# A change to a kernel

A Trainium2 kernel in Tile. Each change is traced through the code before it is run; then its result is given, and at the end why.

## The inputs

From the reference program:

~~~python
D_MODEL = 1024
BATCH = 1
SEQ = 512
DEPTH = 1
D_MIX = D_MODEL
HEAD_DIM = 64
D_ATTN = D_MIX // 2
N_HEADS = D_ATTN // HEAD_DIM
D_CONV = D_MIX - D_ATTN
D_IN = 3 * D_ATTN + 2 * D_CONV
CONV_WIDTH = 31
DILATED_BRANCHES = ((128, 1), (512, 4), (2048, 16))
ATTN_BLOCK = 128
N_GROUPS = 4
EXPERTS_PER_GROUP = 8
N_EXPERTS = N_GROUPS * EXPERTS_PER_GROUP
TOP_K_INNER = 2
D_EXPERT = D_MODEL // 2
MOE_BLOCK = 256
NORM_EPS = 1e-6
N_MOD = 6
CHUNK = 64
Q_BLOCK = 128
N_META = 16
SB_HEADS = 8
SB_HEAD_DIM = 64
GLA_HEADS = 4
GLA_HEAD_DK = 128
GLA_HEAD_DV = 256
GATE_RANK = 16
GATE_TAU = 16.0
D_FF = 2816
CONV_W = 3
N_BRANCHES = 2
EPS = 1e-6
SB_WIDTH = SB_HEADS * SB_HEAD_DIM
GLA_K_WIDTH = GLA_HEADS * GLA_HEAD_DK
GLA_V_WIDTH = GLA_HEADS * GLA_HEAD_DV
IN_WIDTHS = (SB_WIDTH, SB_WIDTH, SB_WIDTH, GLA_K_WIDTH, GLA_K_WIDTH, GLA_V_WIDTH, GLA_V_WIDTH, GATE_RANK, N_BRANCHES * D_MODEL)
_drawn_inputs = setup_inputs
def setup_inputs(seed=0):
    out = dict(first_inputs(seed))
    for name, value in second_inputs(seed + 1).items():
        if name != "x":
            out[name + "_2"] = value
    return out
def setup_inputs(seed=0):
    import zlib
    import numpy as np
    out = dict(_drawn_inputs(seed))
    spreads = {}
    factors = {'b_mod': 2.709,
     'g_norm1': 5.246,
     'conv_b': 8.0,
     'conv_ln_g': 7.401,
     'conv_ln_b': 7.242,
     'g_norm2': 3.135,
     'b_router_group': 8.0,
     'b_router_expert': 7.546,
     'gla_head_norm_2': 4.907,
     'norm_mix_post_2': 3.483,
     'norm_ffn_pre_2': 3.2,
     'conv_b_2': 5.098,
     'norm_ffn_post_2': 4.93}
    for name, (base, spread) in spreads.items():
        noise = np.random.default_rng([zlib.crc32(name.encode()), seed]).standard_normal(out[name].shape)
        drawn = base * np.exp(spread * noise) if base else spread * noise
        out[name] = __import__('jax').numpy.asarray(drawn.astype(out[name].dtype))
    for name, factor in factors.items():
        out[name] = (out[name] * factor).astype(out[name].dtype)
    return out
~~~

## The kernel

This version passes the check below. Parts that the changes do not touch are left out, as marked.

~~~python
import math
from contextlib import ExitStack
import numpy as np
import concourse.bass as bass
import concourse.tile as tile
import concourse.bacc as bacc
from concourse import mybir
from concourse.bass_utils import run_bass_kernel_spmd
F32 = mybir.dt.float32
F32R = mybir.dt.float32r
I32 = mybir.dt.int32
AF = mybir.ActivationFunctionType
OP = mybir.AluOpType
# ... lines 14 to 16 left out
P = 128
T = 512
D = 1024
KD = D // P
# ... lines 21 to 24 left out
NE = 32
DE = 512
COLS = [
    ("b_mod", 48), ("g_norm1", 8), ("w_router", 8 * 36), ("conv_b", 4), ("conv_ln_g", 4), ("conv_ln_b", 4),
    ("conv_w", 4 * 31), ("g_norm2", 8), ("c", 8),
    ("g_final", 8), ("norm_mix_pre", 8), ("b_gk", 4), ("gla_head_norm", 2),
# ... lines 31 to 37 left out
NCOL1 = COFF["g_final"][0]
# ... lines 39 to 41 left out
def pack_inputs(a):
    f = lambda n: np.asarray(a[n])
    parts = {
# ... lines 45 to 47 left out
        "g_norm2": col(f("g_norm2")), "g_final": col(f("g_final")),
# ... lines 49 to 68 left out
    R = lambda a0, n: range(a0, a0 + n * P, P)
# ... lines 70 to 128 left out
def block2_constants():
# ... lines 130 to 138 left out
    rst = np.ones((P, L), np.float32)
# ... lines 140 to 146 left out
    live = [[t, dt, g] for g, t, dt in gens]
# ... lines 148 to 161 left out
def build(nc, tc, I, out, dbg=None):
    with ExitStack() as ctx:
        _build(ctx, nc, tc, I, out, dbg or {})
def _build(ctx, nc, tc, I, out, dbg):
    mm = nc.tensor.matmul
    transpose = nc.tensor.transpose
    act = nc.scalar.activation
    tt = nc.vector.tensor_tensor
# ... lines 170 to 174 left out
    def flat(t):
        return t.rearrange("p a b -> p (a b)")
# ... lines 177 to 179 left out
    const = ctx.enter_context(tc.tile_pool(name="const", bufs=1))
    X = ExitStack()
    xp = X.enter_context(tc.tile_pool(name="X", bufs=1, side="right"))
# ... lines 183 to 218 left out
                t = ring[0].tile([P, 2048], F32, name="raw", tag="raw", bufs=ring[1])
# ... lines 220 to 264 left out
        mm(ps, lh, rh, start=first, stop=False)
        mm(ps, lh, rl, start=False, stop=False)
        mm(ps, ll, rh, start=False, stop=last)
    H2 = ExitStack()
    h2p = H2.enter_context(tc.tile_pool(name="H2", bufs=1, side="right"))
    A = ExitStack()
    big = A.enter_context(tc.tile_pool(name="A", bufs=1, side="right"))
# ... lines 272 to 274 left out
    def cc(name, i=0, n=1):
        o = COFF[name][0] + i
        return cpk1[:, o:o + n] if o < NCOL1 else cpk2[:, o - NCOL1:o - NCOL1 + n]
    xt2 = [xp.tile([P, 4, L], F32, name=f"x{h}") for h in range(2)]
    hT = [t[:, i, :] for t in xt2 for i in range(4)]
    xT = [t[:, NM:] for t in hT]
    ident = const.tile([P, P], F32, name="ident")
    ones = const.tile([P, P], F32, name="ones")
    nc.vector.memset(ones, 1.0)
# ... lines 284 to 297 left out
    NOV = 2 * T // (CAP + 1)
    raw0 = ctx.enter_context(tc.tile_pool(name="raw0", bufs=2))
    raw1 = ctx.enter_context(tc.tile_pool(name="raw1", bufs=2))
# ... lines 301 to 312 left out
    castp = A.enter_context(tc.tile_pool(name="cast", bufs=1, side="right"))
    A1 = ExitStack()
    early = A1.enter_context(tc.tile_pool(name="A1", bufs=1))
    PA = ExitStack()
    pp = PA.enter_context(tc.tile_pool(name="psumA", bufs=1, space=PSUM))
# ... lines 318 to 322 left out
    for h in range(2):
        mm(pc[:, h, :], ones[0:1, :], c1[:, h * 512:(h + 1) * 512], start=True, stop=True)
    act(crow_h2, flat(pc), AF.Silu)
    ccol = early.tile([P, KD], F32, name="ccol")
    tc.keep_in_program_order(act(ccol, cc("c", 0, KD), AF.Silu))
    ccols = early.tile([P, KD, 32], F32, name="ccols")
    for k in range(KD):
        nc.gpsimd.tensor_scalar(ccols[:, k, :], ones[:, 0:32], ccol[:, k:k + 1], None, OP.mult)
# ... lines 331 to 384 left out
    for before, p in zip([None, *items], [*items, None]):
# ... lines 386 to 417 left out
    nc.gpsimd.tensor_tensor(gfp, cc("g_final", 0, 8), cc("norm_mix_pre", 0, 8), OP.mult)
# ... lines 419 to 423 left out
    def mod_gen():
        crow = crow_h2
        for n, (j, h) in enumerate(mod_order):
# ... lines 427 to 443 left out
            if n == 20:
                crow = flat(u)[:, :D]
# ... lines 446 to 448 left out
            pinned(n < 2, tt(modc[:, c:c + 2], macc[:, c:c + 2], cc("b_mod", c, 2), OP.add))
# ... lines 450 to 454 left out
    def mod_columns():
        for ps, ev, c in rows_of:
# ... lines 457 to 460 left out
            tt(modc[:, c:c + 2], ps[:, 256:260:2], cc("b_mod", c, 2), OP.add)
# ... lines 462 to 464 left out
    for k in range(KD):
# ... lines 466 to 471 left out
        mm(pss[g, :], ones[:, 0:32], sq, start=(k < 4), stop=(k >= 4), skip_group_check=True)
    with tc.high_priority(offset=100):
        ev = big.tile([P, T], F32, name="ev", tag="sq", bufs=2)
        act(ev, pss, AF.Copy)
        mm(pst, ones, ev, start=True, stop=True)
# ... lines 477 to 486 left out
    def normed1(k0):
        next(mod)
        next(mod)
        stt(a1[:, k0:k0 + 2], modc[:, 8 + k0:10 + k0], 1.0, cc("g_norm1", k0, 2), OP.add, OP.mult)
# ... lines 491 to 542 left out
    def conv_gen():
        for m in range(4):
            for j in range(31 if m < 3 else 31 - NPT):
                src = u[:, m, 2 + j:2 + j + T]
                w = cc("conv_w", m * 31 + j)
                if j == 0:
                    ts(y[:, m, :], src, w, cc("conv_b", m), OP.mult, OP.add)
# ... lines 550 to 554 left out
        with tc.high_priority(offset=-300):
# ... lines 556 to 648 left out
    wr = lambda k: cc("w_router", 36 * k, 36)
# ... lines 650 to 653 left out
    nc.gpsimd.tensor_tensor(shr, cc("w_router", 0, KD * 36).rearrange("p (k n) -> p k n", n=36),
# ... lines 655 to 658 left out
    for k in range(KD):
        mm(ps[:, :36], ones, shr[:, k, :], start=(k == 0), stop=False)
    mm(ps[:, :36], ones[0:1, :], brow, start=False, stop=True)
    act(cbc, ps[:, :36], AF.Copy)
    A1.close()
    B = ExitStack()
    raw2 = B.enter_context(tc.tile_pool(name="raw2", bufs=6))
    ws.add_pool(raw2, 6, nmoe - 4)
    a2 = const.tile([P, KD], F32, name="a2")
    stt(a2, modc[:, 32:40], 1.0, cc("g_norm2", 0, 8), OP.add, OP.mult)
# ... lines 669 to 685 left out
    def router(st):
# ... lines 687 to 690 left out
        mm(plg[0][0:64, :], cc("w_router", 36 * m, 64), xs, start=(m == 0), stop=(m == KD - 1), skip_group_check=True)
        mm(plg[1][64:128, :], ones[:, 0:64], sq, start=(m == 0), stop=(m == KD - 1), skip_group_check=True)
# ... lines 693 to 709 left out
    def conv_norm():
        ps = p1("psl")
        for m in range(4):
            mm(ps, ones, y[:, m, :], start=(m == 0), stop=(m == 3))
        yield
        with tc.high_priority(offset=PCN):
# ... lines 716 to 719 left out
        with tc.high_priority(offset=PCN):
            tc.keep_in_program_order(nc.scalar.preload_act_table_set("natural_log_exp_and_others"))
            for m in range(4):
                sq = big.tile([P, T], F32, name="sqc", tag=("sq", "t512")[m % 2], bufs=2)
                act(sq, y[:, m, :], AF.Square)
                mm(ps2, ones, sq, start=(m == 0), stop=(m == 3))
# ... lines 726 to 730 left out
        with tc.high_priority(offset=PCN):
            for m in range(4):
                tt(y[:, m, :], y[:, m, :], r, OP.mult)
                act(y[:, m, :], y[:, m, :], AF.Silu, bias=cc("conv_ln_b", m), scale=cc("conv_ln_g", m))
# ... lines 735 to 737 left out
    def pe_taps():
        ps = p1("pyt")
        for i in range(NPT):
# ... lines 741 to 743 left out
            act(dg[:, i % 2, :], ident, AF.Copy, scale=cc("conv_w", 93 + j))
            mm(ps, dg[:, i % 2, :], u[:, 3, 2 + j:2 + j + T], start=(i == 0), stop=(i == NPT - 1))
        with tc.high_priority(offset=PCN):
            tt(y[:, 3, :], ps, y[:, 3, :], OP.add)
    cn = conv_norm()
    for m in range(6):
        if m == 3:
            pe_taps()
            nc.gpsimd.tensor_copy(flat(u)[:, :D], crow_h2)
# ... lines 753 to 760 left out
    for a in range(2):
        mt = big.tile([P, T], F32, name="mt", tag="t512", bufs=2)[:, :4 * NM].rearrange("p (k t) -> p k t", t=NM)
        act(mt, xt2[a][:, :, 0:NM], AF.Square)
        for k in range(4):
            mm(pm[:, :NM], ones, mt[:, k, :], start=(a == 0 and k == 0), stop=(a == 1 and k == 3))
    act(r1m, pm[:, :NM], AF.Sqrt, bias=epsb, scale=1.0 / D)
    nc.vector.reciprocal(r1m, r1m)
    for k in range(KD):
        nc.gpsimd.tensor_tensor(mnm[:, k, :], hT[k][:, 0:NM], r1m, OP.mult)
        nc.gpsimd.tensor_scalar(mnm[:, k, :], mnm[:, k, :], cc("norm_mix_pre", k), None, OP.mult)
# ... lines 771 to 789 left out
    with tc.high_priority(offset=50):
# ... lines 791 to 799 left out
    A.close()
    raw3 = B.enter_context(tc.tile_pool(name="raw3", bufs=5))
    ws.add_pool(raw3, 5, nmoe)
    M = ExitStack()
    mp = M.enter_context(tc.tile_pool(name="M", bufs=1, side="right"))
    ep = B.enter_context(tc.tile_pool(name="E", bufs=2))
    Q = ExitStack()
    rp = Q.enter_context(tc.tile_pool(name="R", bufs=1))
    lg = rp.tile([P, 4, 36], F32, name="lg")
    tt(lg, plg[:, :, 0:36], r4.to_broadcast([P, 4, 36]), OP.mult)
    PA.close()
    PB = ExitStack()
    pp = PB.enter_context(tc.tile_pool(name="psumB", bufs=1, space=PSUM))
# ... lines 813 to 815 left out
    FB = NPR + 2
    NB = FB + NOV
    sid = mp.tile([P, 2, 4], F32, name="sid")
    tsl = mp.tile([P, NB], F32, name="tsl")
    wsl = mp.tile([P, NB], F32, name="wsl")
# ... lines 821 to 823 left out
    h2h = wide(mp, "h2h", "h2h", F32R)[1]
    h2h = [h2h[:, i] for i in range(4)]
    hs2 = [[ep.tile([P, D], F32, name="h2s", tag="x", bufs=3)] for _ in range(3)]
    hs2.append([ep.tile([P, DE], F32, name="h2s", tag=t, bufs=1) for t in ("hs", "hT")])
    for i in range(4):
        act(h2h[i], h2[i], AF.Copy, scale=r4[:, i])
# ... lines 830 to 843 left out
    def scratch(tag, n, *shape):
        t = (rp if n < DE else ep).tile([P, n], F32, name=tag, tag=tag, bufs=1)[:, :math.prod(shape)]
        names = "abcd"[:len(shape)]
        return t.rearrange(f"p ({' '.join(names)}) -> p {' '.join(names)}", **dict(zip(names[1:], shape[1:])))
# ... lines 848 to 862 left out
    eg, es = scratch("s1", 256, 4, 4, 8), sm(4, 8)
# ... lines 864 to 877 left out
    trr = ep.tile([P, 4, 256], F32R, name="trr", tag="oh", bufs=1)
    trlr, onesr = trr[:, 0, 0:P], trr[:, 0, P:2 * P]
    nc.gpsimd.tensor_copy(trlr, trl)
    nc.gpsimd.tensor_copy(onesr, ones)
    psk = pms("psk")
    mm(psk[:, :P], trlr, flat(ohs), start=True, stop=False)
    for i in range(3):
        mm(psk[:, (i + 1) * NE:P], onesr, ohs[:, i:i + 1, :].to_broadcast([P, 3 - i, NE]), start=False, stop=(i == 2))
    rk = psk[:, :P].rearrange("p (i e) -> p i e", e=NE)
    low_rows(0)
    by_tile = lambda v: v[:, None, :].to_broadcast([P, 4, NE])
    def slots_to(dst, q):
        t = scratch("s1", 256, 2, 4, NE)
        tt(t, oh, q[:, None].to_broadcast([P, 2, 4, NE]), OP.mult)
        nc.vector.reduce_sum(dst, t, axis=AX.X)
    q = sm(4, NE)
    ts(q, rk, CAP - 0.5, 8.0 * T, OP.is_ge, OP.mult)
    tt(q, q, by_tile(e64), OP.add)
    tt(q, q, rk, OP.add)
    slots_to(sid0, q)
    def slots():
        tc.keep_in_program_order(nc.vector.reduce_sum(tot, ohs.bitcast(F32).rearrange("p i e -> p e i"), axis=AX.X))
        cn = pms("pcn")[:, :NE]
        mm(cn, ones, tot, start=True, stop=True)
        key, hot, c1, c2, pos, cap, base, t, d, nb, g = [sm(NE) for _ in range(11)]
        def best(oh, k):
            mx = sm(1)
            red(mx, k, axis=AX.X, op=OP.max)
            ts(oh, k, mx, None, OP.is_equal)
        def trade(oh, place):
            at, to = sm(1), sm(1)
            tt(t, oh, pos, OP.mult)
            nc.vector.reduce_sum(at, t, axis=AX.X)
            ts(at, at, float(place), None, OP.subtract)
            ts(to, at, -1.0, None, OP.mult)
            ts(t, pos, float(place), None, OP.is_equal)
            stt(pos, t, at, pos, OP.mult, OP.add)
            stt(pos, oh, to, pos, OP.mult, OP.add)
        stt(key, cn, float(NE), cand, OP.mult, OP.add)
        best(hot, key)
        stt(key, cn, -float(NE), cand, OP.mult, OP.add)
        stt(key, hot, -1.0e5, key, OP.mult, OP.add)
        best(c1, key)
        stt(key, c1, -1.0e5, key, OP.mult, OP.add)
        best(c2, key)
        copy(pos, iota[:, :NE])
        for oh_, place in ((hot, 2 * NPR), (c1, NE - 2), (c2, NE - 1)):
            trade(oh_, place)
        ts(cap, hot, float(CAP), float(CAP), OP.mult, OP.add)
        tt(t, c1, c2, OP.add)
        stt(cap, t, -float(CAP // 2), cap, OP.mult, OP.add)
        ts(t, pos, 2 * NPR + 0.5, float(CAP), OP.is_ge, OP.mult)
        stt(base, pos, float(CAP), t, OP.mult, OP.add)
        ts(t, pos, NE - 1.5, -float(CAP // 2), OP.is_ge, OP.mult)
        tt(base, base, t, OP.add)
        tt(d, cn, cap, OP.subtract)
        nbc = scratch("hs", DE, NE, 4)
        tt(nbc, bc(d, 4), thr[:, None, :].to_broadcast([P, NE, 4]), OP.is_ge)
        nc.vector.reduce_sum(nb, nbc, axis=AX.X)
        nc.vector.tensor_tensor_scan(cs, ones[:, :NE], nb, 0.0, OP.mult, OP.add)
        tt(g, cs, nb, OP.subtract)
        ts(g, g, 128.0, float(FB * P), OP.mult, OP.add)
        tt(g, g, cap, OP.subtract)
        tt(g, g, base, OP.subtract)
        tt(q, rk, by_tile(cap), OP.is_ge)
        tt(q, q, by_tile(g), OP.mult)
        tt(q, q, by_tile(base), OP.add)
        tt(q, q, rk, OP.add)
        slots_to(sid, q)
        eo = sm(NOV + 1 + NE)
        for n, tag in enumerate(("hs", "hT")):
            at = scratch(tag, DE, NE // 2, NE)
            tt(at, iota[:, n * NE // 2:][:, :NE // 2, None].to_broadcast([P, NE // 2, NE]),
               pos[:, None, :].to_broadcast([P, NE // 2, NE]), OP.is_equal)
            tt(at, at, io(NE, NE // 2), OP.mult)
            nc.vector.reduce_sum(eo[:, NOV + 1 + n * NE // 2:][:, :NE // 2], at, axis=AX.X)
        cmp_ = scratch("hs", DE, NOV, NE)
        tt(cmp_, iota[:, 0:NOV][:, :, None].to_broadcast([P, NOV, NE]),
           cs[:, None, :].to_broadcast([P, NOV, NE]), OP.is_ge)
        nc.vector.reduce_sum(eo[:, 0:NOV], cmp_, axis=AX.X)
        ts(eo[:, 0:NOV], eo[:, 0:NOV], float(NE - 1), None, OP.min)
        copy(eo[:, NOV:NOV + 1], cs[:, NE - 1:NE])
        copy(ovf, eo)
# ... lines 961 to 967 stand in the diff
        act(ge, gd, AF.Exp)
        nc.vector.reduce_sum(pg, ge, axis=AX.X)
        nc.vector.reciprocal(pg, pg)
        tc.keep_in_program_order(tt(ex, v2, v1, OP.subtract))
        act(ex, ex, AF.Exp)
        ts(den, ex, 1.0, None, OP.add)
        nc.vector.reciprocal(den, den)
# ... lines 975 to 994 stand in the diff
        copy(wsl, pstab[:, 2 * NB:3 * NB])
    fixed = [False]
    def fix(i):
        return tc.keep_in_program_order(i) if fixed[0] else i
    def gather(base, n, sid, banks=()):
        x = [ep.tile([P, KD, P], F32, name="x", tag="x", bufs=3) for _ in range(n)]
        return x, gather_steps(base, x, sid, list(banks))
    def slots_of(base, x, sid):
        n = len(x) * P
        oh = ep.tile([P, 4, 256], F32R, name="oh", tag="oh", bufs=1)
        if base == 0.0:
            sp = sid
        else:
            sp = ep.tile([P, 2, 4], F32, name="sp", tag="sp")
            tc.keep_in_program_order(ts(sp, sid, base, None, OP.subtract))
        for i in range(4):
            ts(oh[:, i, :n], iota[:, :n], sp[:, 0, i:i + 1], None, OP.is_equal)
            stt(oh[:, i, :n], iota[:, :n], sp[:, 1, i:i + 1], oh[:, i, :n].bitcast(F32), OP.is_equal, OP.add)
            if i % 2:
                yield oh
    def rows_out(x):
        def out(k, ps):
            for b in range(len(x)):
                act(x[b][:, k, :], ps[:, b * P:(b + 1) * P], AF.Identity, bias=sh2(k))
                ts(x[b][:, k + 1, :], ps[:, 256 + b * P:][:, :P], sh2(k + 1), None, OP.add)
        return out
    def row_products(ps, oh, n, k, parts, tiles=range(4)):
        for i in tiles:
            for w in parts:
                fix(mm(ps[k // 2][:, k % 2 * 256:][:, :n], w[i][:, k * P:(k + 1) * P], oh[:, i, :n],
                       start=(i == 0 and w is h2h and k % 2 == 0), stop=(i == 3 and w is h2l and k % 2 == 1),
                       skip_group_check=True))
    def gather_steps(base, x, sid, banks):
        n, out = len(x) * P, rows_out(x)
        for oh in slots_of(base, x, sid):
            yield
        def products(k, parts, tiles=range(4)):
            row_products(ps, oh, n, k, parts, tiles)
        late, ps = None, {}
        done = len(banks)
        if done:
            ps = {k: b("psg") for k, b in enumerate(banks)}
            for i in range(4):
                for k in range(KD):
                    products(k, [h2h], [i])
        for k in range(KD):
            if k // 2 not in ps:
                ps[k // 2] = pms("psg")
            products(k, [h2l] if done else [h2h, h2l])
            if late is not None and k % 2 == 0:
                out(late, ps[late // 2])
            late = k - 1
            yield
        out(late, ps[late // 2])
        yield
    def run(g):
        for _ in g:
            pass
    def both(ps, l, w, i, first, last):
        for b in range(2):
            s = slice(CAP * b, CAP * b + CAP)
            fix(mm(ps[s, :], l[:, s], w[:, 2 * b + i, :], start=first, stop=last, skip_group_check=True))
    def three(ps, l, ws3, i, first, last):
        for g in range(4):
            s = slice(32 * g, 32 * g + 32)
            fix(mm(ps[s, :], l[:, s], ws3[max(g - 1, 0)][:, i, :], start=first, stop=last, skip_group_check=True))
    def gate_up(x, ps, p=None):
        one = p == HOT
        for k in range(KD):
            if p == TRI:
                if k % 4 == 0:
                    w = ws.several(3, 512)
                three(ps, x[:, k, :], w, k % 4, k == 0, k == KD - 1)
                yield
                continue
            if k % (4 if one else 2) == 0:
                w = ws.nxt(512)
            if one:
                fix(mm(ps, x[:, k, :], w[:, k % 4, :], start=(k == 0), stop=(k == KD - 1)))
            else:
                both(ps, x[:, k, :], w, k % 2, k == 0, k == KD - 1)
            yield
    def hidden_T(hs):
        pt = pms("pht")
        for k in range(4):
            fix(transpose(pt[:, k * P:(k + 1) * P], hs[:, k * P:(k + 1) * P], ident))
        return pt
    def hidden(pt, t=None):
        if t is None:
            t = ep.tile([P, 4, P], F32, name="hT", tag="hT", bufs=1)
        act(flat(t), pt, AF.Copy)
        return t
    def down(t, psd, p=None):
        one = p == HOT
        for k in range(4):
# ... lines 1090 to 1096 left out
            if k % 2 == 0 or not one:
                w = ws.nxt(512)
            for n in range(2):
                if one:
                    fix(mm(psd[n], t[:, k, :], w[:, k % 2 * 2 + n, :], start=(k == 0), stop=(k == 3)))
                else:
                    both(psd[n], t[:, k, :], w, n, k == 0, k == 3)
                yield
    def weighted(psd, w, spare=False):
        yh, yl = [(ep.tile([P, D], F32R, name="yx", tag="x", bufs=3) if spare else
                   yp.tile([P, D], F32R, name=n, tag=n)) for n in ("yh", "yl")]
        for n in range(2):
            s = slice(n * 512, (n + 1) * 512)
            act(yh[:, s], psd[n], AF.Copy, scale=w)
            stt(yl[:, s], psd[n], w, yh[:, s].bitcast(F32), OP.mult, OP.subtract)
        return yh, yl
    def slots_T(t, spare=False):
        o = ep.tile([P, T], F32R, name="ohT", tag="hT", bufs=1) if spare else yp.tile([P, T], F32R, name="ohT", tag="ohT")
        tc.keep_in_program_order(ts(o, iota, t, None, OP.is_equal))
        return o
    class RowSums:
        def __init__(self, ps):
            self.pss, self.bank, self.pend = ps("pss"), ps, []
        def ready(self, m):
            if m % 2 == 0:
                if m:
                    self.add()
                self.sq = ep.tile([P, KD, P], F32, name="sq", tag="x", bufs=3).rearrange("p (a k) n -> p a (k n)", a=2)
            act(self.sq[:, m % 2, :], xT[m], AF.Square)
            self.pend.append((m, self.sq[:, m % 2, :]))
        def add(self):
            for m, sq in self.pend:
                for n, w in enumerate((ones[:, 0:32], g2r[:, m, :])):
                    g = m % 2 * 2 + n
                    mm(self.pss[32 * g:32 * g + 32, :], w, sq, start=(m < 2), stop=(m >= 6), skip_group_check=True)
            self.pend = []
        def done(self):
            ev = ep.tile([P, DE], F32, name="ev", tag="hs", bufs=1)
            act(ev, self.pss, AF.Copy)
            s12 = self.bank("ps12")[:, :8].rearrange("p (i n) -> p i n", n=2)
            for i in range(4):
                mm(s12[:, i, :], ev[:, i * P:(i + 1) * P], sel, start=True, stop=True)
            r0, r1, r2 = [rs_[:, n, 1:5] for n in range(3)]
            act(r0, s12[:, :, 0], AF.Sqrt, bias=epsb, scale=1.0 / D)
            nc.vector.reciprocal(r0, r0)
            tt(r1, r0, r0, OP.mult)
            tt(r1, r1, s12[:, :, 1], OP.mult)
            act(r1, r1, AF.Sqrt, bias=epsb, scale=1.0 / D)
            nc.vector.reciprocal(r1, r1)
            tt(r2, r0, r1, OP.mult)
    def scatter(rows, o, bank, ready=lambda m: None):
        yh, yl = rows
        def add(m, ps):
            stt(xT[m], ps, gt2(m), xT[m], OP.mult, OP.add)
            ready(m)
        late = None
        for m in range(KD):
            ps = bank("psx")
            s = slice(m * P, (m + 1) * P)
            fix(mm(ps, yh[:, s], o, start=True, stop=False))
            fix(mm(ps, yl[:, s], o, start=False, stop=True))
            if late:
                add(*late)
            late = m, ps
            yield
        add(*late)
    side, xs = [], {}
    hs = {}
    nothing = lambda: (None for _ in range(8))
    def advance():
        for g in list(side):
            if next(g, g) is g:
                side.remove(g)
    def start_gather(p, sid, banks=()):
        n = 2
        x, g = gather(float(p * P), n, sid, banks)
        xs.update({p + i: x[i] for i in range(n)})
        side.append(g)
    start_gather(0, sid0, (pms, pms, pms, pdn))
    for n in range(7):
# ... lines 1177 to 1188 stand in the diff
        xs.update({p + i: x[i] for i in range(n)})
        *_, oh = slots_of(float(p * P), x, sid)
        yield
        out = rows_out(x)
        for k0 in (0, 4):
            ps = {k // 2: pms("psg") for k in (k0, k0 + 2)}
            for k in range(k0, k0 + 4):
                row_products(ps, oh, n * P, k, [h2h, h2l])
            for k in (k0, k0 + 2):
                out(k, ps[k // 2])
            yield
    def steps(g, n):
        for _ in range(n):
            next(g)
            advance()
    def close_item(q):
        tt(hs[q], hs[q], pu[q], OP.mult)
# ... lines 1206 to 1211 stand in the diff
        if q is not None:
            close_item(q)
        if nx not in xs:
            rest = pick(nx - nx % 2)
            next(rest)
        pg[p] = pgu("pgu")
        g = gate_up(xs[p], pg[p], p)
        steps(g, 4)
        if q is not None:
            pt = hidden_T(hs.pop(q))
            t = hidden(pt)
        if rest:
            next(rest)
        steps(g, 4)
        hs[p] = ep.tile([P, DE], F32, name="hs", tag="hs", bufs=1)
        act(hs[p], pg[p], AF.Silu)
        late = nothing()
        if q is not None:
            psd = [pdn("pdn"), pdn("pdn")]
            steps(down(t, psd, q), 8)
            o = slots_T(tsl[:, q:q + 1])
            late = scatter(weighted(psd, wsl[:, q:q + 1]), o, pms)
        if rest:
            next(rest)
        pu[p] = pgu("pgu")
        g = gate_up(xs[p], pu[p], p)
        for _ in range(2):
            steps(g, 4)
            for _ in range(4):
                next(late)
        run(late)
    q = items[-1]
    close_item(q)
    t = hidden(hidden_T(hs.pop(q)))
    fixed[0] = False
    psd = [pdn("pdn"), pdn("pdn")]
    o_last = slots_T(tsl[:, q:q + 1])
    run(down(t, psd))
    last = weighted(psd, wsl[:, q:q + 1])
    n_over = nc.values_load(ovf[0:1, NOV:NOV + 1], min_val=0, max_val=NOV)
    main = ws
    with tc.For_i(0, n_over, 1) as o:
        cols = ep.tile([P, 3], F32, name="cols")
        copy(cols[:, 0:1], ovb[:, bass.ds(o, 1)])
        copy(cols[:, 1:2], tsl[:, bass.ds(o + FB, 1)])
        copy(cols[:, 2:3], wsl[:, bass.ds(o + FB, 1)])
        e = nc.sync.value_load(ovf[0:1, bass.ds(o, 1)], min_val=0, max_val=NE - 1)
        ws = Stream([(I["w_moe"][bass.ds(e, 1), i, :, :].rearrange("a p n -> (a p) n"), (2048,), False)
                     for i in range(6)])
        ws.add_pool(raw2, 6)
        (x,), g = gather(cols[:, 0:1], 1, sid)
        run(g)
        pgo = [pgu("pg"), pgu("pu")]
        for h in range(2):
            run(gate_up(x, pgo[h], HOT))
        ho = ep.tile([P, DE], F32, name="hs", tag="hs", bufs=1)
        act(ho, pgo[0], AF.Silu)
        tt(ho, ho, pgo[1], OP.mult)
        t = hidden(hidden_T(ho), ep.tile([P, KD, P], F32, name="x", tag="x", bufs=3)[:, :4])
        pdo = [pdn("pdn"), pdn("pdn")]
        run(down(t, pdo, HOT))
        run(scatter(weighted(pdo, cols[:, 2:3], True), slots_T(cols[:, 1:2], True), pms))
    ws = main
    PB.close()
    PB = ExitStack()
    pp = PB.enter_context(tc.tile_pool(name="psumB2", bufs=1, space=PSUM))
    pns, psx, pdn, pvv = pb("ns", 1), pb("sx", 2), pb("dn", 2), pb("vv", 3)
    tc.keep_in_program_order(nc.scalar.preload_act_table_set("sqrt_and_others"))
    class Halves:
        def tile(self, shape, dt, name, tag, bufs):
            if tag == "whi":
                self.t = raw1.tile([P, 2048], dt, name="wsplit", tag="raw", bufs=2)
            return self.t[:, :1024] if tag == "whi" else self.t[:, 1024:]
    ws.pool, ws.rc, ws.rings, ws.lo = Halves(), 2, ws.rings[:1], tt
    ws.rings[0][3], ws.pin = len(plan), nmoe + 1
    ws.hold_at(nmoe + 2)
    ws.load()
    ws.cast(ws.i + 2)
    uh = wide(mp, "uh", "h2h", F32R)[0]
    ult, _ = halves("ul", F32R)
# ... lines 1292 to 1297 left out
    shift = ep.tile([P, DE], F32, name="shift", tag="hT", bufs=1)[:, :256]
# ... lines 1299 to 1308 left out
        raw = []
# ... lines 1310 to 1337 left out
    def spread(r, bank):
        dg = flat(ep.tile([P, KD, P], F32, name="dg", tag="x", bufs=3))[:, :T]
# ... lines 1340 to 1342 left out
        mm(ps, ones, dg, start=True, stop=True)
# ... lines 1344 to 1371 left out
    B.close()
    HP = ctx.enter_context(tc.tile_pool(name="H", bufs=1))
# ... lines 1374 to 1383 left out
    def psum_pool(name, n1, n2):
        st = ExitStack()
        pool = st.enter_context(tc.tile_pool(name=name, bufs=1, space=PSUM))
# ... lines 1387 to 1415 left out
    E = ((O5, NM + T // 2), (NM + T // 2, L))
    def part(ap, a):
        return ap[:, E[a][0]:E[a][1]]
    class Sums:
# ... lines 1420 to 1424 left out
        def flush(self, a, last=True):
            for sq in self.pend[a]:
                mm(self.ps[a], ones, part(sq, a), start=(self.n[a] == 0), stop=last)
# ... lines 1428 to 1445 left out
    for k in range(KD):
        stt(xT[k], xT[k], cc("g_final", k), rsf, OP.mult, OP.mult)
    dr = ctx.enter_context(tc.tile_pool(name="dram", bufs=1, space=DRAM))
# ... lines 1449 to 1451 left out
    M.close()
    H2.close()
    X.close()
    C = ExitStack()
    cp = C.enter_context(tc.tile_pool(name="C", bufs=1, side="right"))
# ... lines 1457 to 1484 left out
    sp_ = SB.enter_context(tc.tile_pool(name="SB", bufs=1, side="right"))
# ... lines 1486 to 1503 left out
    PB.close()
# ... lines 1505 to 1511 left out
    def decay(m):
        t, g = t5("ga"), t5("gg")
        for a in range(2):
# ... lines 1515 to 1517 left out
            act(t[:, s], ps, AF.Abs, bias=cc("b_gk", m))
            ts(g[:, s], ps, cc("b_gk", m), 0.0, OP.add, OP.min)
# ... lines 1520 to 1643 left out
    def sb_meta():
# ... lines 1645 to 1667 left out
        po = p1("psm")
        for h in range(8):
            b, hp = h % 2, h // 2
            mm(po[64 * b:64 * b + 64, hp * NM:(hp + 1) * NM], sv[:NM, 0, h * 64:(h + 1) * 64],
               z[:, (4 * b + hp) * NM:(4 * b + hp + 1) * NM], start=True, stop=True)
        copy(sbT[:, :, 0:NM], po[:, :4 * NM].rearrange("p (a t) -> p a t", t=NM))
# ... lines 1674 to 1710 left out
        slot = (7 * g + li) % 4
# ... lines 1712 to 1736 left out
    PS.close()
# ... lines 1738 to 1741 left out
    SB.close()
    GT = ExitStack()
    gp = GT.enter_context(tc.tile_pool(name="GT", bufs=1, side="right"))
# ... lines 1745 to 1765 left out
    def rec_gen():
        for c in range(5):
            n = P if c < 4 else NM
            if c < 4:
# ... lines 1770 to 1773 left out
                act(flat(kt), pt, AF.Copy)
# ... lines 1775 to 1777 left out
            for g in range(2):
                ps = p1("po")
# ... lines 1780 to 1811 left out
    GT.close()
    C.close()
    C = ExitStack()
    cp = C.enter_context(tc.tile_pool(name="C2", bufs=1, side="right"))
    PS.close()
# ... lines 1817 to 1827 left out
    ts(hn, cc("gla_head_norm", 0, 2), 1.0 / 32, None, OP.mult)
    oh, ol = rows(s8b("oha"), s8b("ohb")), rows(s8b("ola"), s8b("olb"))
    pn, pss = p2("pn"), []
    for d in range(2):
# ... lines 1832 to 1837 left out
        for a in range(2):
            for h in range(4):
                mm(pn[32 * h:32 * h + 32, a, :H5], ones[:, 0:32], ends(sqs[h])[:, a], start=(d == 0), stop=(d == 1),
# ... lines 1841 to 1849 left out
    for g in range(2):
        pss.append(gate_mm())
        for h in (2 * g, 2 * g + 1):
            pr = p2("pr")
            q = slice(32 * h, 32 * h + 32)
            for a in range(2):
                mm(pr[:, a, :H5], ones[q, :], ends(rh)[q, a], start=True, stop=True)
# ... lines 1857 to 1880 left out
    hT = rows(*hTt)
    mx = rows(s8("mxa"), s8("mxb"))
    PS.close()
# ... lines 1884 to 1896 left out
    def mix_out(m, a):
        ps = pso.pop((m, a))
        act(part(mx[m], a), ps, AF.Copy, scale=cc("norm_mix_post", m))
# ... lines 1900 to 1917 left out
        with tc.high_priority(offset=100):
            su.rstd(a, r, D)
    C.close()
    C = ExitStack()
    cp = C.enter_context(tc.tile_pool(name="C3", bufs=1, side="right"))
    nh = rows(s8("nha", F32R), s8("nhb", F32R))
    nl = rows(s8("nla", F32R), s8("nlb", F32R))
    def h_gen(a):
        for k in range(KD):
            with tc.high_priority(offset=200):
                t, h, g = cp.tile([P, T], F32, name="t", tag="y", bufs=3)[:, :E[a][1] - E[a][0]], part(hT[k], a), cc("norm_ffn_pre", k)
# ... lines 1929 to 1953 left out
            mm3(pg[:, s], wh[:, kk, :], wl[:, kk, :], nh[kk][:, x], nl[kk][:, x], kk == 0, kk == KD - 1)
            yield
    def ffn_mm(m):
        ps, pg = p2("pup"), p1("pg")
        if m == 0:
            wg, ws.order = None, True
            for a in range(2):
                g = h_gen(a)
                for _ in range(1):
                    next(g)
                if a == 0:
                    wu = ws.nxt(P)
                for n, _ in enumerate(up_gen(wu, ps, (a,))):
                    if n == 4 and wg is None:
                        wg = ws.nxt(P)
                    next(g, None)
                wg = wg or ws.nxt(P)
                run(gate_gen(wg, pg, slice(256 * a, 256 * a + 256)))
            ws.order = False
        else:
            run(up_gen(ws.nxt(P), ps))
            run(gate_gen(ws.nxt(P), pg))
        return ps, pg
    ah, al, alg = {}, {}, {}
    def ffn_tile(m, ps, pg):
        u = t5("u")[:, :2 * HC].rearrange("p (a b) -> p a b", b=HC)
        for a in range(2):
            o = NM - 2 + 256 * a
            tt(u[:, a], ps[:, a, :HC], r2[:, o:o + HC], OP.mult)
        y = cp.tile([P, T], F32, name="y", tag="y", bufs=3)
        y2 = y.rearrange("p (a b) -> p a b", b=256)
        act(y2, u[:, :, 0:256], AF.Identity, bias=cc("conv_b2", m), scale=cc("conv_w2", 3 * m))
        for j in (1, 2):
            stt(y2, u[:, :, j:j + 256], cc("conv_w2", 3 * m + j), y2, OP.mult, OP.add)
        act(y, y, AF.Gelu_apprx_tanh)
        nc.gpsimd.tensor_tensor(y, y, r2[:, NM:], OP.mult)
        tt(y, y, pg, OP.mult)
        ah[m] = cp.tile([P, T], F32R, name="ah", tag="ah", bufs=13)
        if m % 11 % 4 == 0:
            alg[0] = s8("al", F32R)
        al[m] = alg[0][:, m % 11 % 4, :T]
        split(ah[m], al[m], y)
    def flat_rows(*tiles):
        return [flat(t)[:, i * D:(i + 1) * D] for t in tiles for i in range(2)]
    h1t = [flat(s8("h1t"))[:, :2 * D].rearrange("p (i d) -> p i d", d=D) for _ in range(2)]
    gpost = cp.tile([P, D], F32, name="gpost")
    nc.gpsimd.dma_start(gpost, I["g_post"])
    ssq = cp.tile([P, 4, 2], F32, name="ssq")
    rt = cp.tile([P, 5], F32, name="rt")
    def residual_T(k):
        pt = p1("pt")
        for i in range(4):
            transpose(pt[:, i * P:(i + 1) * P], hT[k][:, NM + i * P:NM + (i + 1) * P], ident)
        for a in range(2):
            act(h1t[a][:, :, k * P:(k + 1) * P], pt[:, a * 256:(a + 1) * 256].rearrange("p (i d) -> p i d", d=P), AF.Copy)
    def down_mm(banks, half, f, i, w):
        s = slice(i * P, (i + 1) * P)
        mm3(banks[i], ah[f][:, s], al[f][:, s], w[0], w[1], f % 11 == 0, f % 11 == 10)
    def ffn_down(part, ev):
        for h in range(2):
            banks = [p1("pd") for _ in range(4)] if h == 1 else [t[:, i, :] for t in (p2("pd"), p2("pd")) for i in range(2)]
            f, ws_ = 11 * part, []
            for nf in (2, 2, 2, 2, 2, 1):
                w = ws.nxt(512)
                ws_ += [(f + q, (w[0][:, q, :], w[1][:, q, :])) for q in range(nf)]
                f += nf
                if nf == 1 or f % 11 != 10:
                    for i, q in ([(i, q) for q in ws_ for i in range(4)] if nf > 1 else
                                 [(i, q) for i in range(4) for q in ws_]):
                        down_mm(banks, h, q[0], i, q[1])
                    ws_ = []
            ev(h, banks)
    def keep(h, banks):
        for i in range(4):
            (copy if i % 2 else lambda o, x: act(o, x, AF.Copy))(f0[i][:, h * 512:(h + 1) * 512], banks[i])
    def finish(h, banks):
        s = slice(h * 512, (h + 1) * 512)
        for i in range(4):
            if h == 0:
                ots.append(cp.tile([P, D], F32, name="ot", tag="ot", bufs=4))
# ... lines 2034 to 2040 stand in the diff
                continue
            r = rt[:, i:i + 1]
            tt(r, ssq[:, i, 0:1], ssq[:, i, 1:2], OP.add)
            act(r, r, AF.Sqrt, bias=epsb, scale=1.0 / D)
            nc.vector.reciprocal(r, r)
            for a in range(2):
                c = slice(a * 512, (a + 1) * 512)
                stt(ot[:, c], ot[:, c], r, h1t[i // 2][:, i % 2, c], OP.mult, OP.add)
                if i == 3:
                    dma(out[0, i * P:(i + 1) * P, c], ot[:, c])
            if i < 3:
                dma(out[0, i * P:(i + 1) * P, :], ot)
    ots = []
    su = Sums([p1("psum"), p1("psum")])
    r2 = HP.tile([P, L], F32, name="rstd2", tag="rstd2", bufs=2)
    for half in range(2):
        for m in range(11 * half, 11 * half + 11):
            pss = ffn_mm(m)
            if m == 0:
                for a in range(2):
                    su.rstd(a, r2, D)
                for k in range(KD):
                    dump(f"h1_{k}", hT[k])
            ffn_tile(m, *pss)
            if 1 <= m <= KD:
                residual_T(m - 1)
        if half == 0:
            f0 = flat_rows(s8("f0a"), s8("f0b"))
        ffn_down(half, finish if half else keep)
    PS.close()
    C.close()
def kernel(**inputs):
    arrays = pack_inputs(inputs)
    nc = bacc.Bacc("TRN2", target_bir_lowering=False, num_devices=1)
    I = {k: nc.dram_tensor(k, v.shape, mybir.dt.from_np(v.dtype), kind="ExternalInput").ap()
         for k, v in arrays.items()}
    out = nc.dram_tensor("out", (1, T, D), F32, kind="ExternalOutput").ap()
    with tile.TileContext(nc) as tc:
        build(nc, tc, I, out)
    r = run_bass_kernel_spmd(nc, [arrays], core_ids=[0])
    return r.results[0]["out"]
~~~

## The check

Each version is built for the chip and then run in the instruction-level simulator with its race detector on. The run must end, and the outputs must be finite and agree with the reference within bounds. A version can fail by a data race, a semaphore race, a deadlock, NaN or inf, wrong values, a read of memory that it has not written, or a refusal by the build. The simulator fills memory that was never written with NaN and refuses most reads of bytes that still belong to an earlier tile. Tile gives a tile its slot at its first write; tiles of one tag take their slots in the order in which the code first writes them, while other ready work may be reordered; a deadlock over slots is found when the kernel is built.

## Change 1, to the kernel above

~~~diff
--- before.py
+++ after.py
@@ -961,7 +961,6 @@
         tc.keep_in_program_order(ts(ovb, iota[:, :NOV], 128.0, float(FB * P), OP.mult, OP.add))
     cs = sm(NE)
     def route_rest():
-        slots()
         gd, ge, pg, ex, den = sm(4, 4), sm(4, 4), sm(4), sm(4), sm(4)
         wk = [sm(4), sm(4)]
         tc.keep_in_program_order(tt(gd, lg[:, :, 0:4], bc(gmx, 4), OP.subtract))
@@ -975,20 +974,21 @@
         tt(wk[0], den, pg, OP.mult)
         tt(wk[1], wk[0], ex, OP.mult)
         pstab = pms("pstab")
+        tabs = ep.tile([P, KD, P], F32, name="tabs", tag="x", bufs=3)
         for k in range(2):
             blk, pos, c = sm(4), sm(4), scratch("s1", 256, 4, NB - 1)
             tc.keep_in_program_order(stt(c, io(NB - 1), 128.0, bc(sid[:, k, :], NB - 1), OP.mult, OP.subtract))
             ts(c, c, -127.5, None, OP.is_le)
             nc.vector.reduce_sum(blk, c, axis=AX.X)
             stt(pos, blk, -128.0, sid[:, k, :], OP.mult, OP.add)
-            vv = scratch(("hs", "hT")[k], DE, 4, 3, NB)
+            vv = flat(tabs)[:, k * 12 * NB:(k + 1) * 12 * NB].rearrange("p (i a b) -> p i a b", i=4, a=3)
             tt(vv[:, :, 0, :], io(NB), bc(blk, NB), OP.is_equal)
             tt(vv[:, :, 1, :], vv[:, :, 0, :], bc(tok, NB), OP.mult)
             tt(vv[:, :, 2, :], vv[:, :, 0, :], bc(wk[k], NB), OP.mult)
             for i in range(4):
                 po = rp.tile([P, P], F32, name="po", tag="po", bufs=3)
                 ts(po, iota[:, :P], pos[:, i:i + 1], None, OP.is_equal)
-                mm(pstab[:, :3 * NB], po, flat(vv[:, i]), start=(k == 0 and i == 0), stop=(k == 1 and i == 3))
+                fix(mm(pstab[:, :3 * NB], po, flat(vv[:, i]), start=(k == 0 and i == 0), stop=(k == 1 and i == 3)))
         t = sm(NB)
         ts(t, pstab[:, :NB], 1000.0, -1000.0, OP.mult, OP.add)
         tt(tsl, pstab[:, NB:2 * NB], t, OP.add)
@@ -1177,12 +1177,8 @@
         advance()
         if n == 1:
             low_rows(1, 2, 3)
-    route_rest()
+    slots()
     g2r = mp.tile([P, KD, 32], F32, name="g2r")
-    for k in range(KD):
-        nc.gpsimd.tensor_scalar(g2r[:, k, :], ones[:, 0:32], cc("g_final", k), cc("g_final", k), OP.mult, OP.mult)
-    Q.close()
-    yp = B.enter_context(tc.tile_pool(name="Y", bufs=1))
     def pick(p):
         n = 2
         x = [ep.tile([P, KD, P], F32, name="x", tag="x", bufs=3) for _ in range(n)]
@@ -1206,6 +1202,13 @@
     pg, pu = {}, {}
     for at in range(len(items)):
         p, q = items[at], items[at - 1] if at else None
+        if at == 1:
+            fixed[0] = True
+            route_rest()
+            for k in range(KD):
+                nc.gpsimd.tensor_scalar(g2r[:, k, :], ones[:, 0:32], cc("g_final", k), cc("g_final", k), OP.mult, OP.mult)
+            Q.close()
+            yp = B.enter_context(tc.tile_pool(name="Y", bufs=1))
         nx = items[at + 1] if at + 1 < len(items) else p
         fixed[0] = at > 0
         rest = None
@@ -2034,7 +2037,7 @@
             z, ot = f0[i][:, s], ots[i]
             tt(z, banks[i], z, OP.add)
             act(t5("sqf")[:, :512], z, AF.Square, accum_out=ssq[:, i, h:h + 1])
-            (nc.gpsimd.tensor_tensor if h else tt)(ot[:, s], z, gpost[:, s], OP.mult)
+            tt(ot[:, s], z, gpost[:, s], OP.mult)
             if h == 0:
                 if i == 3:
                     act(rt[:, 4:], ssq[:, i, 0:1], AF.Sqrt)
~~~

### Trace

1. Hunks in the diff's order.
 - `route_rest` loses its `slots()` call.
 - A new tile `tabs` is [P, 8, 128] F32 in `ep`, tag `x`, bufs 3.
 - `vv` becomes a view of `tabs` instead of scratch `hs`/`hT`.
 - The `pstab` matmuls go through `fix`.
 - `slots()` is called where `route_rest()` stood. The `g2r` fill, `Q.close()` and opening `yp` leave that place.
 - At `at == 1` the loop sets `fixed[0] = True`, runs `route_rest()`, fills `g2r`, closes Q (pool `R`) and opens `Y`.
 - In `finish`, the h=1 product with `gpost` moves from GpSimd to VectorE.

2. Does `vv` fit? `NOV = 2*T//(CAP+1)`. `CAP` is not printed, but `both` uses two slices of CAP over 128 rows, so CAP = 64 and NOV = 1024//65 = 15. `trade(hot, 2*NPR)` with `NE-2` and `NE-1` fills positions 0..31: pairs, hot, one companion, two small. That gives NPR = 14, FB = 16, NB = 31. For k=0 the slice is [0:372], for k=1 [372:744], and 744 <= 1024. Independently of NPR, the old scratch needed 12*NB <= 512, so 24*NB <= 1024. The rearrange with i=4, a=3 leaves b=31. `flat(vv[:, i])` is 93 contiguous floats, and `pstab[:, :3*NB]` is 93 of a bank's 512. Shapes agree.

3. Does every matmul read written bytes of `tabs`? The three `tt` calls write a=0, 1 and 2 for all four i and all NB before the `mm` of that k. The unused tail 744..1023 is never read.

4. Names: `slots()` reads the enclosing `q`, which the main loop rebinds to an item number. `slots()` now runs before the loop, so `q` is still the tile `sm(4, NE)`. `slots_to` reads the enclosing `oh`, also before the loop. `route_rest` binds `pg`, `t`, `pos`, `c` and `ex` locally, so the dictionaries `pg` and `pu` stay intact. It reads `lg`, `gmx`, `v1`, `v2`, `tok`, `sid`, `tsl` and `wsl` from outside, and trip 0 of the loop assigns none of those. The helper bodies of `sm`, `io` and `bc` are left out. The added block rebinds only `k` and `yp`, and the loop body does not use `k`.

5. Who needs the results of `route_rest`, and when?
 - `sid` is written in `slots()`; the first non-zero-base `slots_of` comes after it.
 - `tsl` is first read in `slots_T(tsl[:, q:q+1])`, under `if q is not None`, so at at=1 and after `route_rest`.
 - `wsl` is first read in `weighted` on the same trip.
 - `yp` is first used in `weighted`/`slots_T` at at=1, after it is opened.
 - `g2r` is read only in `RowSums.add`, whose construction is not in this loop's printed lines.
 Trip 0 takes none of these paths: `late = nothing()` and no `down`.

6. Tag `x`, the place of most risk. Three `h2s` tiles come first and are the sources for `low_rows`, traced by n=1. The gather then takes x0 and x1. `tabs` is third, taking the slot x2 used to take. Live tiles at the start of at=1 are x0 (last read by the up pass of item 0), x1 and `tabs`: three of three. If items begin 0, 1, 2 (the list is left out), nx = 2 at at=1 and `pick(2)` asks for two tiles, x2 and x3.
 Does either wait for x1? x1's last reader is the up pass of item 1, which is pinned after the pick's products. A wait there would leave `psg` unevacuated and could close a cycle. Slots are handed out from a free pool, however, not by strict rotation. x0's readers, the matmuls of trip 0, precede all of this. Apart from the `tt` calls that fill it, the readers of `tabs` are the eight `pstab` matmuls, traced before `pick`. The two slots that come free are therefore x0's and `tabs`'s, exactly enough for x2 and x3, and neither needs x1.

7. Could the pinned PE order hold the release of `tabs` back? With `fixed[0] = True` set before `route_rest`, the eight matmuls stand ahead of pick's `row_products` and of item 1's gate pass. Each waits for a `po` (bufs 3), written by an unpinned `ts` from `pos` and freed by the matmul three earlier. `pos` comes from `c` in scratch `s1` (bufs 1). The c of k=1 is pinned on VectorE behind k=0's work, the `po` writes included, so besides k=0's `ts` and `reduce_sum` it needs the `po` slot that k=0's first `pstab` matmul frees; none of these depends on a later pin. No cycle forms. Had they stayed unpinned, they could only drift; the pin helps here.

8. Tags `hs` and `hT`. Trip 0 writes `hs[0]` into the one `hs` slot, and it lives until `hidden_T(hs.pop(0))` at at=1. If `route_rest` still took scratch `hs` between them, it would wait for a release that comes after it. The hunk moves `vv` to `tabs`, so no `hs` or `hT` is asked for inside `route_rest`. The scratches of `slots()` on those tags end with their reductions, before trip 0. `c` uses `s1` from `rp`, since 256 < DE.

9. PSUM. `pstab` takes a `pms` bank at at=1. The first gather's advances are: two for `slots_of`, k=0..7, then a last `out`, which makes 11. Seven are in the prologue and four more in `steps(g, 4)` of trip 0. All its banks are then evacuated in trace order before `pstab`. `psk` (through `rk`) is last read in `slots()`, at its old place. `pstab` is read by `ts`, `tt` and `copy`, none pinned behind later work. It is a single accumulation group in its own bank, start at k=0,i=0 and stop at k=1,i=3, eight full-128-partition outputs. The pin cannot reorder start against the rest.

10. Pool `R` closes later, so its tiles only live longer. Trip 0 opens no pool on top of it. `Y` opens after the close, as before, into the same place, so space is unchanged. `tabs` adds no slot to tag `x`.

11. Weight stream: trip 0 now calls `ws.nxt` before the pinned VectorE ops of `route_rest`. If it casts there (that code is left out), the casts could sit ahead of them. Their slots are freed by matmuls of item 0 or earlier if look-ahead stays within the ring. No printed line makes a cast of trip 0 need item 1's matmuls.

12. ScalarE: `Exp` now comes after the `Silu` of trip 0. The Trainium skill's ScalarE page says the compiler back end puts a table load before each activation that needs one, so only time is spent.

13. The `finish` hunk: `ot`, `z` and `gpost` are all in SBUF in F32 and start at partition 0. That is legal for VectorE, whose two SBUF inputs share a quadrant. `z` is written by the preceding `tt`, and Tile tracks that read-after-write. Later `stt` reads and writes `ot` on the same engine, also tracked. Values are the same product.

14. Weighing: no certain fault appears. The riskiest new access is `tabs` in tag `x`; `pick`'s wait for slots behind it is met because the matmuls that read `tabs` are the pinned `mm(pstab...)` lines ahead of `pick`, and x0 is done. What remains is a build deadlock through unseen stream pins or a differing item order. The forecast is that the version passes.

Verdict before the run: it passes the check (chance of passing: 80 in 100).

### Result

The version passed the check. It also gave the right result on a Trainium2 chip.

## Why change 1 passed

A near version deadlocked:

~~~text
DeadlockException: Deadlock detected!
Tile uh_5838 (needed by I-5841, InstActivation from kernel.py::1295) is waiting for a slot of tag 'h2h' of pool 'M' (bufs=1); all of that tag's slots are held by h2h_2202.
Tile raw_2707 (needed by I-2708, InstDMACopy from kernel.py::225) is waiting for a slot of tag 'raw' (without tag= or offset=, a tile's tag is its name) of pool 'raw3' (bufs=5); all of that tag's slots are held by raw_2171, raw_2173, raw_2175, raw_2177, raw_2179.
Tile hs_2568 (needed by I-2569, InstTensorTensor from kernel.py::984) is waiting for a slot of tag 'hs' (without tag= or offset=, a tile's tag is its name) of pool 'E' (bufs=1); all of that tag's slots are held by hs_2496.
[cut]
~~~

From that version to this one:

~~~diff
--- before.py
+++ after.py
@@ -975,4 +975,5 @@
         tt(wk[1], wk[0], ex, OP.mult)
         pstab = pms("pstab")
+        tabs = ep.tile([P, KD, P], F32, name="tabs", tag="x", bufs=3)
         for k in range(2):
             blk, pos, c = sm(4), sm(4), scratch("s1", 256, 4, NB - 1)
@@ -981,5 +982,5 @@
             nc.vector.reduce_sum(blk, c, axis=AX.X)
             stt(pos, blk, -128.0, sid[:, k, :], OP.mult, OP.add)
-            vv = scratch(("hs", "hT")[k], DE, 4, 3, NB)
+            vv = flat(tabs)[:, k * 12 * NB:(k + 1) * 12 * NB].rearrange("p (i a b) -> p i a b", i=4, a=3)
             tt(vv[:, :, 0, :], io(NB), bc(blk, NB), OP.is_equal)
             tt(vv[:, :, 1, :], vv[:, :, 0, :], bc(tok, NB), OP.mult)
~~~

Moving `route_rest()` into trip `at == 1` places it while `hs[0]` is live. Trip 0 writes `hs[p] = ep.tile([P, DE], F32, name="hs", tag="hs", bufs=1)`, and its last reader, `hidden_T(hs.pop(q))`, is written after `route_rest()` in trip 1. The near version kept `vv = scratch(("hs", "hT")[k], DE, 4, 3, NB)`, which for k=0 asks for that single `hs` slot. Its message says so: `hs_2568`, needed by an InstTensorTensor at line 984 (by the hunk headers, the first `tt(vv...)`), waits while `hs_2496`, likely trip 0's hidden tile, holds the slot. The transposes that would free it go through `fix` and come after the pinned `pstab` matmuls, which need `vv`. The `raw` and `h2h` waits are likely downstream.

This version puts `vv` in `tabs`, tag `x`, bufs 3. By trip 1 the earlier `h2s` tiles on that tag have been released, x1 holds one slot, x0 (its last reader already traced in trip 0) has or is about to release another, and `tabs` needs only one more. Apart from the `tt` calls that fill it, its readers, the `pstab` matmuls, precede `pick`'s first `row_products`, so its slot and x0's come free for the next pair. The rule, one slot per buf of a tag, held until its tile's last access, fits the code and the message.

The trace in hindsight. The forecast was right. Step 8 decided it: `hs` has one slot, held from trip 0 to `hidden_T`, and the hunk stops asking for it. Step 6 closed the replacement's own risk, assuming items begin 0, 1, 2, a list left out.

Step 6 counts x0 among the "Live tiles at the start of at=1": x0's last reader is traced in trip 0, so x0 may still hold its slot there or be about to release it; its conclusion stands.

Step 2 derives CAP = 64, NPR = 14, NB = 31 from use, and 744 floats fit 1024. Step 11 rested on left-out stream lines; the passing build settles that doubt, and the chip run supports the values.

To carry over. When a block of Tile code moves into a software-pipelined loop, list each scratch tag it uses and check whether a one-slot tag is held there by a tile whose last reader comes later and is pinned behind the block.
